# A change to a kernel

A Trainium2 kernel in raw Bass. Each change is traced through the code before it is run; then its result is given, and at the end why.

## The inputs

From the reference program:

~~~python
D_MODEL = 1024
BATCH = 1
SEQ = 256
DEPTH = 2
N_MIXERS = 2
N_NSA_LAYERS = (DEPTH + 1) // 2
N_HG_LAYERS = DEPTH // 2
EPS = 1e-6
ROPE_THETA = 10000.0
NSA_HEADS = 16
NSA_KV_GROUPS = 4
NSA_HPG = NSA_HEADS // NSA_KV_GROUPS
NSA_HEAD_DIM = D_MODEL // NSA_HEADS
NSA_Q_W = NSA_HEADS * NSA_HEAD_DIM
NSA_KV_W = NSA_KV_GROUPS * NSA_HEAD_DIM
NSA_IN = 2 * NSA_Q_W + 6 * NSA_KV_W + 3 * NSA_HEADS
CMP_BLOCK = 32
CMP_STRIDE = 16
CMP_HIDDEN = 4 * NSA_HEAD_DIM
SEL_BLOCK = 64
SEL_TOPK = 16
WINDOW = 512
NSA_QBLOCK = 128
HG_EXPAND = 128
HG_HEADS = D_MODEL // HG_EXPAND
HG_KDIM = HG_EXPAND
HG_VDIM = D_MODEL // HG_HEADS
HG_K_W = HG_HEADS * HG_KDIM
HG_V_W = HG_HEADS * HG_VDIM
HG_IN = 2 * HG_K_W + 2 * HG_V_W
HG_CHUNK = 64
kernel_name = "nsa_hgrn2_interleaved_hybrid"
_drawn_inputs = setup_inputs
def setup_inputs(seed: int = 0) -> dict:
    key = jax.random.key(seed)
    ks = jax.random.split(key, 16)
    nrm = lambda k, shape: jax.random.normal(k, shape, jnp.float32)
    w = lambda k, shape, fan_in: nrm(k, shape) * fan_in ** -0.5
    hd = NSA_HEAD_DIM
    return {
        "x": nrm(ks[0], (BATCH, SEQ, D_MODEL)),
        "norm_w": 1.0 + 0.01 * nrm(ks[1], (DEPTH, D_MODEL)),
        "nsa_w_in": w(ks[2], (N_NSA_LAYERS, D_MODEL, NSA_IN), D_MODEL),
        "nsa_pe_k": 0.02 * nrm(ks[3], (N_NSA_LAYERS, CMP_BLOCK, hd)),
        "nsa_pe_v": 0.02 * nrm(ks[4], (N_NSA_LAYERS, CMP_BLOCK, hd)),
        "nsa_wk1": w(ks[5], (N_NSA_LAYERS, CMP_BLOCK * hd, CMP_HIDDEN), CMP_BLOCK * hd),
        "nsa_wk2": w(ks[6], (N_NSA_LAYERS, CMP_HIDDEN, hd), CMP_HIDDEN),
        "nsa_wv1": w(ks[7], (N_NSA_LAYERS, CMP_BLOCK * hd, CMP_HIDDEN), CMP_BLOCK * hd),
        "nsa_wv2": w(ks[8], (N_NSA_LAYERS, CMP_HIDDEN, hd), CMP_HIDDEN),
        "nsa_w_out": w(ks[9], (N_NSA_LAYERS, NSA_Q_W, D_MODEL), NSA_Q_W),
        "hg_w_in": w(ks[10], (N_HG_LAYERS, D_MODEL, HG_IN), D_MODEL),
        "hg_lb_logits": 0.5 * nrm(ks[11], (DEPTH, HG_K_W)),
        "hg_norm": 1.0 + 0.01 * nrm(ks[12], (N_HG_LAYERS, HG_V_W)),
        "hg_w_out": w(ks[13], (N_HG_LAYERS, HG_V_W, D_MODEL), HG_V_W),
        "final_norm": 1.0 + 0.01 * nrm(ks[14], (D_MODEL,)),
    }
def setup_inputs(seed=0):
    import zlib
    import numpy as np
    out = dict(_drawn_inputs(seed))
    spreads = {}
    factors = {'norm_w': 6.819,
     'nsa_pe_k': 8.0,
     'nsa_pe_v': 32.893,
     'hg_norm': 60.462,
     'final_norm': 33.144}
    for name, (base, spread) in spreads.items():
        noise = np.random.default_rng([zlib.crc32(name.encode()), seed]).standard_normal(out[name].shape)
        drawn = base * np.exp(spread * noise) if base else spread * noise
        out[name] = __import__('jax').numpy.asarray(drawn.astype(out[name].dtype))
    for name, factor in factors.items():
        out[name] = (out[name] * factor).astype(out[name].dtype)
    return out
~~~

## The kernel

This version passes the check below. Parts that the changes do not touch are left out, as marked.

~~~python
from contextlib import ExitStack
import numpy as np
import concourse.bass as bass
from concourse import mybir
P = 128
D = 1024
S = 256
KT = D // P
TT = S // P
UW = 512
H, G, R, HD = 16, 4, 4, 64
CB, CS, NC, NP_ = 32, 16, 15, 32
CH = 256
HH = 8
EPS = 1e-6
NEG = -1e30
NQ = 4
IDLE = (5, 1)
LEVELS = [1, 2, 4, 8, 16, 32, 64]
F32 = mybir.dt.float32
FR = mybir.dt.float32r
BF16 = mybir.dt.bfloat16
U8 = mybir.dt.uint8
ALU = mybir.AluOpType
ACT = mybir.ActivationFunctionType
AX = mybir.AxisListType
NSA_Q, NSA_KC, NSA_KS, NSA_KW, NSA_GL, NSA_Z = 0, 1024, 1536, 2048, 2560, 2608
UNITS = [("nsa", NSA_KS), ("nsa", NSA_KC), ("nsa", NSA_KW), ("nsa", NSA_Q), ("nsa", NSA_Q + UW),
         ("nsa", NSA_Z), ("nsa", NSA_Z + UW), ("nsa_out", 0), ("nsa_out", UW),
         ("hg", 2048), ("hg", 2560), ("hg", 1024), ("hg", 0), ("hg", 1536), ("hg", 512),
         ("hg", 3072), ("hg", 3584), ("hg_out", 0), ("hg_out", UW)]
U_KS, U_KC, U_KW, U_Q0, U_Q1, U_Z0, U_Z1, U_O0, U_O1 = range(9)
V_V0, V_V1, V_F0, V_Q0, V_F1, V_Q1, V_Z0, V_Z1, V_O0, V_O1 = range(9, 19)
NRAW = 2
NS = 4
S_BANKS = (4, 5, 6, 3)
PT_BANKS = (7, 1)
ITEMS = [(0, gp, 2 * gp + g2, rp, None) for gp in range(2) for rp in range(2) for g2 in range(2)]
ITEMS += [(1, gp, 2 * gp + g2, rp, b) for gp in range(2) for rp in range(2) for b in range(2)
          for g2 in range(2)]
NI = len(ITEMS)
NPAIR = NI // 2
JOBS = [(i, gp) for i in range(2) for gp in range(2)]
PAIR_JOB = [JOBS.index(ITEMS[2 * m][:2]) for m in range(NPAIR)]
JOB_LAST = [max(m for m in range(NPAIR) if PAIR_JOB[m] == j) for j in range(4)]
Z_GROUPS = [("pb", u, m2) for u in (U_Z0, U_Z1) for m2 in range(2)]
Z_BANKS = (2, 3, 2, 0)
Z_LAG = 2
Z_ORDER = [(V_Z0, 0), (V_Z1, 0), (V_Z0, 1), (V_Z1, 1)]
STEPS_L = ["diag"] + LEVELS
BEFORE = (3, 2, 2, 3, 3, 2, 1)
AMONG = (6, 7, 8, 9, 10, 11)
ACT_TURNS = (6, 8, 9, 10, 12, 14, 16, 17, 18, 19, 20, 21)
def schedule():
    out = []
    def add(*step, banks=()):
        out.append((step, tuple(banks)))
    def pa(u, t, bank, slices=range(4)):
        for sl in slices:
            add("pa", u, t, sl, banks=(bank,))
    def pb(u, m2, bank, slices=range(4)):
        for sl in slices:
            add("pb", u, m2, sl, banks=(bank,))
    def stage(j):
        for half in range(2):
            add("stage", j, half, banks=(4 + half,))
# ... lines 67 to 103 left out
    fill += [(("pa", u, 0, sl), 2) for u in (U_O0, U_O1) for sl in range(4)]
    def filler(n):
        for _ in range(n):
            if fill:
                step, bank = fill.pop(0)
                add(*step, banks=(bank,))
    add("cmp2", 1, banks=(6,))
    stage(6)
    filler(BEFORE[0])
    add("sc", 0, banks=(7,))
    filler(BEFORE[1])
    stage(7)
    add("scT", 0, banks=(7,))
    filler(BEFORE[2])
    add("sc", 1, banks=(7,))
    filler(BEFORE[3])
    add("scT", 1, banks=(7,))
    filler(BEFORE[4])
    add("pcT", 0, banks=(7,))
    add("s", 0, banks=(S_BANKS[0],))
    filler(BEFORE[5])
    add("pcT", 1, banks=(1,))
    for n in range(1, NS):
        add("s", n, banks=(S_BANKS[n],))
    filler(BEFORE[6])
    for m in range(NPAIR):
        pair = (2 * m, 2 * m + 1)
        for n in pair:
            add("pt", n, banks=(PT_BANKS[n % 2],))
        for n in pair:
            if n + NS < NI:
                add("s", n + NS, banks=(S_BANKS[n % NS],))
        filler(AMONG.count(m))
        for c2 in range(2):
            if m:
                add("pv", m - 1, c2, banks=(0,))
    for c2 in range(2):
        add("pv", NPAIR - 1, c2, banks=(0,))
    filler(len(fill))
    pa(U_O0, 1, 4)
    pa(U_O1, 1, 5, range(0, 2))
    add("hT", 1, 0, 0, banks=(0,))
# ... lines 146 to 176 left out
    for step, bank in zs:
# ... lines 178 to 190 left out
def bank_key(step):
    if step[0] in ("pa", "pb"):
        return step[:3]
    if step[0] == "pv":
        return ("pv", PAIR_JOB[step[1]])
    return step
SCHEDULE = schedule()
# ... lines 198 to 200 left out
    for n, (step, banks) in enumerate(SCHEDULE):
# ... lines 202 to 211 left out
USES, LAST = bank_uses()
UNIT_FIRST, UNIT_LAST = {}, {}
# ... lines 214 to 217 left out
def split_places():
    places, before = ({}, {}), 0
    for u in range(2, len(UNITS)):
        free, used = UNIT_LAST[u - 2], UNIT_FIRST[u]
        for q in range(NQ):
            before = n = max(before, min(used - 1, free + SPREAD[u][q]))
            assert n < used
            places[0].setdefault(n, []).append((u, q))
            places[1].setdefault(min(used - 1, n + LAG.get(u, 2)), []).append((u, q))
    return places
FIRST_ORDER = (("w", 0), ("h", 0), ("h", 1), ("w", 1), ("h", 2), ("h", 3), ("w", 2), ("w", 3), ("h", 4), ("h", 5), ("w", 4),
               ("h", 6), ("h", 7), ("w", 5), ("w", 6), ("w", 7))
def split_count(u, kk):
    return kk + 1 if u == 0 else KT + NQ * (u - 1) + kk // 2 + 1
SPREAD = {U_KW: (3, 3, 4, 5), U_Q0: (9, 10, 11, 12), U_Q1: (5, 6, 7, 8), U_Z0: (6, 8, 10, 12),
          U_Z1: (3, 4, 9, 11), U_O0: (12, 18, 32, 39), U_O1: (32, 38, 46, 54), V_V0: (0, 0, 0, 2),
          V_V1: (0, 0, 1, 1), V_F0: (0, 0, 0, 0), V_Q0: (0, 0, 1, 3), V_F1: (0, 4, 4, 5),
          V_Q1: (1, 2, 2, 4), V_Z0: (0, 0, 2, 3), V_Z1: (3, 4, 11, 23), V_O0: (0, 3, 5, 8),
          V_O1: (4, 5, 5, 6)}
GATED_LAG = 2
LAG = {U_O0: 4, U_O1: 4}
SPLIT_HI_AT, SPLIT_LO_AT = split_places()
def program(nc, t_in, out):
    with ExitStack() as ctx:
        def sb(name, shape, dt=F32, scope=ctx):
            return scope.enter_context(nc.sbuf_tensor(name, shape, dt))
        raw = sb("raw", [P, NRAW, KT, UW])
# ... lines 245 to 247 left out
        h_hi = sb("h_hi", [P, KT, S], FR)
# ... lines 249 to 251 left out
        ident = sb("ident", [P, P])
# ... lines 253 to 271 left out
        gate = sb("gate", [P, TT, 48])
# ... lines 273 to 279 left out
        v_tok = sb("v_tok", [P, TT, 2, G, HD], F32, nsa)
        kc_pad = sb("kc_pad", [P, 2, G, P], FR, nsa)
        vc_bd = sb("vc_bd", [P, 2, P], F32, nsa)
        zT = sb("zT", [P, KT, S], F32, nsa)
# ... lines 284 to 303 left out
        prob_t = sb("prob_t", [P, 4, 512], F32, att)
        s_c = sb("s_c", [P, TT, 512], F32, att)
        p_ct = s_c
        xn_1 = p_ct[:].rearrange("p i c -> p (i c)")
        cst = sb("cst", [P, 2, 3, 16], F32, att)
        att.close()
        s_ct = prob_t[:, 3]
        nsa.close()
        hg = ExitStack()
        qa = sb("qa", [P, HH, S], F32, hg)
        kb = sb("kb", [P, HH, S], F32, hg)
        fg = sb("fg", [P, HH, S], F32, hg)
        ft = sb("ft", [P, HH, S], F32, hg)
# ... lines 317 to 324 left out
        bank = [ctx.enter_context(nc.psum_tensor(f"bank{b}", [P, 512], F32)) for b in range(8)]
        def sem(name):
            return ctx.enter_context(nc.semaphore(name))
# ... lines 328 to 347 left out
        idents = sem("idents")
# ... lines 349 to 372 left out
        gate_v = sem("gate_v")
        cmp_v = sem("cmp_v")
        cmp_exp = sem("cmp_exp")
        cmp_scaled = sem("cmp_scaled")
# ... lines 377 to 381 left out
        y_hi = sem("y_hi")
# ... lines 383 to 399 left out
        def wait_full(eng, key):
            b, k = USES[key]
            eng.wait_ge(filled[b], k + 1)
        def wait_taken(eng, key):
            b, k = USES[key]
            eng.wait_ge(drained[b], k + 1)
        def taken(key):
            return drained[USES[key][0]]
        def bk(key):
            return bank[USES[key][0]]
        def wait_residual(eng, u, t):
            wait_taken(eng, ("pa", u, t))
            wait_taken(eng, ("pa", u + 1, t))
        def wait_unit_used(eng, u):
            wait_full(eng, bank_key(SCHEDULE[UNIT_LAST[u]][0]))
        def wait_pv(eng, it):
            m = it // 2
            if m == JOB_LAST[PAIR_JOB[m]]:
                wait_full(eng, ("pv", PAIR_JOB[m]))
            else:
                eng.wait_ge(pv_done, m + 1 - sum(j < m for j in JOB_LAST))
        def z_rows(group):
            return zT[:, 2 * group:2 * group + 2].rearrange("p k s -> p (k s)")
        def bc(ap, n, at):
            shape = list(ap.shape)
            return ap.unsqueeze(at).broadcast_to(shape[:at] + [n] + shape[at:])
        def level_totals(s, hh):
            hs = slice(4 * hh, 4 * hh + 4)
            if s == 1:
                return fg[:, hs]
            at = S - 2 * S // s
            return ft[:, hs, at:at + S // s]
        def skipped(lv):
            return LEVELS[lv - 1] if lv and LEVELS[lv - 1] >= 16 else 0
        def totals(s, hh):
            return level_totals(s, hh).rearrange("p h (b u) -> p h b u", u=2)
        def scale_item(pool, it):
            pool.wait_ge(scale_d, it + 1)
            nb = 4 if ITEMS[it][0] == 0 else 2
            v = lambda ap: ap.rearrange("p (a b) -> p a b", a=nb)
            pb_ = prob[:, it % (NS + 1)]
            nc.gpsimd.tensor_tensor(v(pb_), v(pb_), bc(scl[:, it, 0:nb], 512 // nb, 2),
                                    ALU.mult).then_inc(scaled, 1)
        def split_parts(u, q):
            if u not in (U_Z0, U_Z1):
                sl = slice(2 * q, 2 * q + 2)
                return [(w_hi[:, u % 2, sl], raw[:, u % NRAW, sl], w_lo[:, u % 2, sl])]
            tile = lambda w, kk: w[:, u % 2, kk].rearrange("p (r g d) -> p r g d", r=R, d=HD)
            return [(tile(w_hi, kk), raw[:, u % NRAW, kk].rearrange("p (g r d) -> p r g d", r=R, d=HD), tile(w_lo, kk))
                    for kk in (2 * q, 2 * q + 1)]
        CONST_LOADS = [(rope_c[:], t_in["c_rope_c"]), (c_mask[:], t_in["c_mask"]),
                       (c_valid[:], t_in["c_valid"]), (tri, t_in["c_tri"]),
                       (pe_t[:], t_in["pe"]), (lbl[:], t_in["lb"]),
                       (w2[:, 0], t_in["w2k"].rearrange("(c p) d -> p c d", p=P)),
                       (w2[:, 1], t_in["w2v"].rearrange("(c p) d -> p c d", p=P))]
        N_CONST = len(CONST_LOADS)
        STAGE = [(U_KS, 0), (U_KS, 1), (U_KW, 0), (U_KW, 1), (U_Q0, 0), (U_Q0, 1), (U_Q1, 0), (U_Q1, 1)]
        block = ctx.enter_context(nc.Block())
        def load_w1(eng, kv):
            w = t_in["w1" + kv].rearrange("(a j d) h -> a d j h", a=2, d=HD)
            for a in range(2):
                eng.dma_start(w1[a * HD:(a + 1) * HD], w[a]).then_inc(w1_in["kv".index(kv)], 16)
        @block.sync
        def _(sp):
            sp.dma_start(x[:, 0], t_in["x"][0:P, :]).then_inc(x_in[0], 16)
            for u, (kind, col) in enumerate(UNITS):
# ... lines 466 to 477 left out
                if kind == "nsa_out":
                    w = w.rearrange("(gp g2 r d) n -> g2 d gp r n", gp=2, g2=2, r=R)
                    for g2 in range(2):
                        for gp in range(2):
                            sp.dma_start(dst[g2 * HD:(g2 + 1) * HD, gp * R:(gp + 1) * R], w[g2][:, gp]).then_inc(raw_in[u % NRAW], 16)
                    continue
                w = w.rearrange("(k p) n -> p k n", p=P)
# ... lines 485 to 499 left out
        def raw_count(u):
            return 16 * sum(4 if UNITS[m][0] == "nsa_out" else 2 for m in range(u % NRAW, u + 1, NRAW) if m >= NRAW)
        @block.tensor
        def _(pe):
            def mm(o, lhsT, rhs, start, stop):
                return nc.tensor.matmul(o, lhsT, rhs, start=start, stop=stop, skip_group_check=True)
            def parts(u, kk):
                pe.wait_ge(lo_done, split_count(u, kk))
            def act_ready(L, t, u):
                if u in (U_O0, U_O1):
                    pe.wait_ge(y_lo, 2 * t + 2)
                elif u in (V_O0, V_O1):
                    for q in range(2):
                        wait_taken(pe, ("yT", t, q))
                else:
                    for q in range(2 if L else 4):
                        wait_taken(pe, ("hT", L, t, q))
            for n, (step, banks) in enumerate(SCHEDULE):
# ... lines 518 to 629 left out
                elif kind == "sc":
                    i = step[1]
                    wait_taken(pe, ("kcT",))
                    for j in range(4 + i, 8, 2):
                        for half in range(2):
                            wait_taken(pe, ("stage", j, half))
                    for g in range(G):
                        for part in range(2):
                            m = mm(ps[:], kc_pad[:, part, g], q2[:, g * R:(g + 1) * R, i * P:(i + 1) * P],
                                   g == 0 and part == 0, g == G - 1 and part == 1)
                elif kind == "scT":
                    i = step[1]
                    wait_taken(pe, ("sc", i))
                    for r in range(R):
                        m = nc.tensor.transpose(ps[:, r * P:(r + 1) * P], s_ct[:, r * P:(r + 1) * P], ident[:])
                elif kind == "pcT":
                    i = step[1]
                    pe.wait_ge(cmp_scaled, i + 1)
                    for r in range(R):
                        m = nc.tensor.transpose(ps[:, r * P:(r + 1) * P], s_c[:, i, r * P:(r + 1) * P], ident[:])
                elif kind == "s":
                    i, gp, g, rp_, br = ITEMS[step[1]]
                    if step[1] == 0:
                        for half in range(2):
                            wait_taken(pe, ("stage", 7, half))
                        pe.wait_ge(idents, 3)
                    for r2 in range(2):
                        h = g * R + 2 * rp_ + r2
                        for part in range(2):
                            keys = k2[:, part, :, g, 0:P] if i == 0 else k2[:, part, br, g]
                            mm(ps[:, r2 * S:(r2 + 1) * S], q2[:, h, i * P:(i + 1) * P], keys, r2 == 0 and part == 0, False)
                    if i == 0:
# ... lines 662 to 666 left out
                    pe.wait_ge(scaled, it + 1)
                    for c in range(4):
                        m = nc.tensor.transpose(ps[:, c * P:(c + 1) * P], prob[:, it % (NS + 1), c * P:(c + 1) * P], ident[:])
                elif kind == "pv":
                    pair = (2 * step[1], 2 * step[1] + 1)
                    i, gp = ITEMS[pair[0]][:2]
                    if first:
                        wait_taken(pe, ("cmp2", 1))
                        wait_taken(pe, ("pcT", i))
                        mm(ps[:], vc_bd[:, gp], p_ct[:, i], True, False)
                    if step[2] == 0:
                        for it in pair:
                            wait_taken(pe, ("pt", it))
                    c2 = step[2]
                    for it in pair:
                        _, _, g, rp_, br = ITEMS[it]
                        vb, kt = (c2, 0) if i == 0 else (br, c2)
                        o = ps[(g % 2) * HD:(g % 2 + 1) * HD, rp_ * S:(rp_ + 1) * S].rearrange("p (r q) -> p r q", r=2)
                        probs = prob_t[:, it % 4].rearrange("p (r c q) -> p c r q", r=2, c=2)[:, c2]
                        m = mm(o, v_tok[:, kt, vb, g], probs, False, last_of_bank)
                elif kind == "lev":
                    _, lv, hh, c = step
                    if lv == 0:
                        for m2 in range(2):
                            wait_taken(pe, ("pb", (V_Q0, V_Q1)[hh], m2))
                        pe.wait_ge(k_lin, hh + 1)
# ... lines 693 to 731 left out
        HI_KEYS = [step for step, _ in SCHEDULE if step[0] == "yT" or step[:2] == ("hT", 1)]
        def squares(act, norm, t):
            unused = stg[:, 0].rearrange("p c q -> p (c q)") if norm == 0 else xn_1 if (norm, t) == (1, 0) else junk[:]
            nc.scalar.activation(unused, x[:, t], ACT.Square, accum_out=stat[:, norm, 0, t:t + 1]).then_inc(sumsq, 1)
            act.wait_ge(sumsq, TT * norm + t + 1)
            act.wait_ge(eps_set, 1)
            nc.scalar.activation(stat[:, norm, 1, t:t + 1], stat[:, norm, 0, t:t + 1], ACT.Sqrt,
                                 scale=1.0 / D, bias=eps_t[:]).then_inc(root, 1)
        @block.scalar
        def _(act):
            def split_hi(u, quarters=range(NQ)):
                if u >= 2:
                    wait_unit_used(act, u - 2)
                if u >= NRAW:
                    act.wait_ge(raw_in[u % NRAW], raw_count(u))
                for q in quarters:
                    if u == 1:
                        act.wait_ge(second_in[q // 2], 16)
                    for dst, src, _ in split_parts(u, q):
                        m = nc.scalar.activation(dst, src, ACT.Copy)
                    m.then_inc(hi_done, 1)
            def h0_hi_part(t, kk):
                wait_full(act, ("hT", 0, t, kk // 2))
                ps = bk(("hT", 0, t, kk // 2))
                nc.scalar.activation(h_hi[:, kk, t * P:(t + 1) * P], ps[:, kk % 2 * P:(kk % 2 + 1) * P], ACT.Copy,
                                     scale=g_cols[:, kk:kk + 1]).then_inc(h0_hi, 1)
            act.dma_start(ident[:], t_in["ident"]).then_inc(ident_in, 16)
            act.dma_start(g_rows[0:KT], t_in["norm_w"][0].rearrange("(k p) -> k p", p=P)).then_inc(g_cols_in, 16)
            act.wait_ge(eps_set, 1)
            nc.scalar.activation(rsum[:, 0, 0:1], eps_t[:], ACT.Sqrt).then_inc(act_step, 1)
            wait_taken(act, ("gc",))
            for n, (step, _) in enumerate(SCHEDULE):
                kind, key = step[0], bank_key(step)
                if LAST.get(key) == n:
                    ps = bk(key)
                    if step == ("hT", 0, 0, 0):
                        for what, kk in FIRST_ORDER:
                            if what == "h":
                                h0_hi_part(0, kk)
                            else:
                                act.wait_ge(first_in[kk // 2], 16)
                                nc.scalar.activation(w_hi[:, 0, kk], raw[:, 0, kk], ACT.Copy).then_inc(hi_done, 1)
                    elif step == ("hT", 0, 1, 0):
                        for kk in range(KT):
# ... lines 776 to 779 left out
                        split_hi(1)
                        nc.scalar.activation(ident_r[:], ident[:], ACT.Copy).then_inc(idents, 1)
                        nc.scalar.activation(ident_b[:], ident[:], ACT.Copy).then_inc(idents, 1)
                    elif kind == "yT" or (kind == "hT" and step[1] == 1):
                        t, q = (step[2], step[3]) if kind == "hT" else (step[1], step[2])
                        wait_full(act, key)
                        nc.scalar.activation(h_hi[:, 4 * q:4 * q + 4, t * P:(t + 1) * P],
                                             ps[:].rearrange("p (k s) -> p k s", k=4), ACT.Copy).then_inc(taken_hi, 1)
                    elif kind == "pa" and step[1] in (U_KS, U_KW, U_Q0, U_Q1):
                        j = STAGE.index(step[1:3])
                        if j >= 2:
                            wait_full(act, ("stage", j - 2, 1))
                        act.wait_ge(r_sum, j + 1)
                        if step[1] in (U_KS, U_KW):
                            nc.scalar.activation(stg[:, j % 2, 0:4].rearrange("p g (u d) -> p g u d", u=2),
                                                 bc(rp[:, 2, 0:G * HD].rearrange("p (g d) -> p g d", d=HD), 2, 2), ACT.Copy).then_inc(r_hi, 1)
                        else:
                            nc.scalar.activation(stg[:, j % 2, :, 0:HD], rp[:, 2].rearrange("p (h d) -> p h d", d=HD), ACT.Copy).then_inc(r_hi, 1)
                    elif kind == "stage":
                        _, j, half = step
# ... lines 800 to 803 left out
                        else:
                            h0 = 8 * (u - U_Q0) + 4 * half
                            dst = q2[:, h0:h0 + 4, t * P:(t + 1) * P]
                        nc.scalar.activation(dst, ps[:].rearrange("p (k s) -> p k s", k=4), ACT.Copy).then_inc(taken(key), 1)
                    elif kind == "cmp1":
                        if step[1]:
                            wait_full(act, ("cmpT", 0))
                        wait_full(act, key)
                        nc.scalar.activation(hid[:], ps[:, 0:CH], ACT.Copy).then_inc(taken(key), 1)
                        if step[1] == 0:
                            load_w1(act, "v")
# ... lines 815 to 822 left out
                    elif kind == "glT":
                        wait_full(act, key)
                        nc.scalar.activation(gate[:], ps[:, 0:TT * 48].rearrange("p (t c) -> p t c", t=TT), ACT.Copy).then_inc(taken(key), 1)
                    elif kind == "kcT":
                        act.wait_ge(zeros, 3)
# ... lines 828 to 830 left out
                                m = nc.scalar.activation(kc_pad[:, part, g, g * NP_:(g + 1) * NP_],
                                                         ps[:, part * P + g * NP_:part * P + (g + 1) * NP_], ACT.Copy)
                                if part == 1 and g == G - 1:
                                    m.then_inc(taken(key), 1)
                    elif kind == "sc":
                        wait_full(act, key)
                        nc.scalar.activation(s_ct, ps[:], ACT.Copy).then_inc(taken(key), 1)
                        if step[1] == 0:
                            act.wait_ge(lb_v, 1)
                            nc.scalar.activation(lb[:, 1:3], lb[:, 1:3], ACT.Exp).then_inc(lb_e, 1)
                    elif kind == "scT":
                        act.wait_ge(cmp_v, step[1] + 1)
                        nc.scalar.activation(s_c[:, step[1]], s_c[:, step[1]], ACT.Exp).then_inc(cmp_exp, 1)
                    elif kind == "pcT":
                        wait_full(act, key)
                        nc.scalar.activation(p_ct[:, step[1]], ps[:], ACT.Copy).then_inc(taken(key), 1)
                    elif kind == "pt" and step[1] in ACT_TURNS:
                        it = step[1]
                        wait_pv(act, it - 4)
                        wait_full(act, key)
                        nc.scalar.activation(prob_t[:, it % 4], ps[:], ACT.Copy).then_inc(taken(key), 1)
                    elif kind == "s":
                        it = step[1]
                        i = ITEMS[it][0]
                        if it >= NS + 1:
                            wait_full(act, ("pt", it - NS - 1))
                        act.wait_ge(rowmax, it + 1)
                        nb = 4 if i == 0 else 2
# ... lines 859 to 867 left out
                    elif kind == "pa" and step[1] in (V_V0, V_V1):
                        u, t = step[1], step[2]
                        wait_full(act, key)
                        nc.scalar.activation(v_hg[:, t, (u - V_V0) * UW:(u - V_V0 + 1) * UW], ps[:], ACT.Copy).then_inc(taken(key), 1)
                    elif kind == "pb" and step[1] in (V_F0, V_F1, V_Q0, V_Q1):
                        u, m2 = step[1], step[2]
# ... lines 874 to 885 left out
                        wait_full(act, key)
                        sq = fg[:].rearrange("p h s -> p (h s)")[:, o * 512:(o + 1) * 512]
                        nc.scalar.activation(sq, ps[:], ACT.Square).then_inc(o_sq, 1)
                        if hh == 1:
                            act.wait_ge(o_sum, 2 * c + 2)
                            nc.scalar.activation(ostat[:, c, 1], ostat[:, c, 0], ACT.Sqrt, scale=1.0 / P, bias=eps_t[:]).then_inc(o_root, 1)
                    elif kind == "pv":
                        i, gp = JOBS[key[1]]
                        half = (slice(None), slice(4 * gp, 4 * gp + 4), slice(i * P, (i + 1) * P))
                        wait_taken(act, key)
                        nc.scalar.activation(h_hi[half], zT[half], ACT.Copy).then_inc(y_hi, 1)
                    if key == ("pb", U_KC, 1):
                        act.wait_ge(wg_in, 16)
                        nc.scalar.activation(wg_hi[:], wg[:], ACT.Copy).then_inc(wg_hi_d, 1)
                        act.wait_ge(const_in, 16 * N_CONST)
                        nc.scalar.activation(tri_b[:], tri, ACT.Copy).then_inc(idents, 1)
                    if key == ("pb", V_F0, 0):
                        act.wait_ge(levels_in, 16)
                        nc.scalar.activation(l_mask[:].rearrange("p l q -> p (l q)"), l_land, ACT.Copy).then_inc(masks_cast, 1)
                    if key == ("pa", U_O1, 0):
                        wait_residual(act, U_O0, 0)
# ... lines 907 to 920 left out
                        t = step[2]
                        wait_taken(act, key)
                        nc.scalar.activation(junk[:, UW:D], x[:, t, UW:D], ACT.Square, accum_out=st(0)).then_inc(sumsq, 1)
                        act.wait_ge(sumsq, 2 * TT + t + 1)
                        act.wait_ge(act_step, 3 + 2 * t)
                        nc.scalar.activation(st(1), st(0), ACT.Sqrt, scale=1.0 / D, bias=st(4)).then_inc(root, 1)
                for u, q in SPLIT_HI_AT.get(n, []):
                    split_hi(u, [q])
        @block.vector
        def _(dve):
            steps = [0]
            def step_(ins):
                ins.then_inc(vec_step, 1)
                steps[0] += 1
            def settled():
                dve.wait_ge(vec_step, steps[0])
            V = nc.vector
            def split_lo(u, quarters=range(NQ)):
                for q in quarters:
                    dve.wait_ge(hi_done, split_count(u, 2 * q))
                    for hi, src, lo in split_parts(u, q):
                        m = V.tensor_tensor(lo, src, hi.bitcast(F32), ALU.subtract)
                    m.then_inc(lo_done, 1)
            def gated_lo(job):
                i, gp = JOBS[job]
                half = (slice(None), slice(4 * gp, 4 * gp + 4), slice(i * P, (i + 1) * P))
                dve.wait_ge(y_hi, job + 1)
                V.tensor_tensor(h_lo[half], zT[half], h_hi[half].bitcast(F32), ALU.subtract).then_inc(y_lo, 1)
            def norm(nrm, t, dst, g_n, sig):
                dve.wait_ge(root, TT * nrm + t + 1)
                V.reciprocal(stat[:, nrm, 2, t:t + 1], stat[:, nrm, 1, t:t + 1]).then_inc(rstd, 1)
                dve.wait_ge(rstd, TT * nrm + t + 1)
                dve.wait_ge(g_in[g_n], 16)
                V.scalar_tensor_tensor(dst, x[:, t], stat[:, nrm, 2, t:t + 1], g_row[:], ALU.mult, ALU.mult).then_inc(sig, 1)
            def item_scale(it):
                i, gp, g, rp_, br = ITEMS[it]
                nb = 4 if i == 0 else 2
                wait_taken(dve, ("s", it))
                V.reciprocal(rrec[:, it, 0:nb], rsum[:, it, 0:nb]).then_inc(recip_d, 1)
                dve.wait_ge(recip_d, it + 1)
                h0 = g * R + 2 * rp_
                gv = gate[:, i].rearrange("p (h b) -> p h b", b=3)[:, h0:h0 + 2]
                if i == 0:
                    V.tensor_tensor(scl[:, it].rearrange("p (r b) -> p r b", r=2), rrec[:, it].rearrange("p (r b) -> p r b", r=2),
                                    gv[:, :, 1:3], ALU.mult).then_inc(scale_d, 1)
                else:
                    V.tensor_tensor(scl[:, it, 0:2], rrec[:, it, 0:2], gv[:, :, 1 + br], ALU.mult).then_inc(scale_d, 1)
            V.memset(eps_t[:], EPS).then_inc(eps_set, 1)
            V.memset(rp[:, 0, 0:S], 0.0).then_inc(rp_zero, 1)
            V.memset(ones, 1.0).then_inc(ones_set, 1)
            V.memset(flat[HD:P, :, :, :, NC:CS], 0.0).then_inc(flat_zero, 1)
            dve.wait_ge(ident_in, 16)
            V.tensor_tensor(fold[:], ident[:, 0:HD], ident[:, HD:P], ALU.add).then_inc(fold_set, 1)
            wait_full(dve, ("gc",))
            V.tensor_copy(g_cols[:], bk(("gc",))[:, 0:KT]).then_inc(taken(("gc",)), 1)
            wait_taken(dve, ("gc",))
            def h0_lo_part(t, kk):
                hk = ("hT", 0, t, kk // 2)
                dve.wait_ge(h0_hi, KT * t + kk // 2 * 2 + 2)
                part = (slice(None), kk, slice(t * P, (t + 1) * P))
                m = V.scalar_tensor_tensor(h_lo[part], bk(hk)[:, kk % 2 * P:(kk % 2 + 1) * P], g_cols[:, kk:kk + 1],
                                           h_hi[part].bitcast(F32), ALU.mult, ALU.subtract)
                if kk % 2:
                    m.then_inc(taken(hk), 1)
            def rstd_diag(t):
                dve.wait_ge(root, t + 1)
                V.reciprocal(stat[:, 0, 2, t:t + 1], stat[:, 0, 1, t:t + 1]).then_inc(rstd, 1)
                dve.wait_ge(rstd, t + 1)
                dve.wait_ge(ident_in, 16)
                V.tensor_scalar(diag[:, t], ident[:], stat[:, 0, 2, t:t + 1], None, ALU.mult).then_inc(diag_set, 1)
            for n, (step, _) in enumerate(SCHEDULE):
                kind, key = step[0], bank_key(step)
                if LAST.get(key) == n:
# ... lines 994 to 1068 left out
                    elif kind == "pb" and step[1] in (U_Z0, U_Z1):
                        wait_full(dve, key)
                        both = lambda ap: ap.rearrange("p (j s) -> p j s", j=2)
                        V.tensor_tensor(both(z_rows(Z_GROUPS.index(key))), both(ps[:]), bc(rs_row, 2, 1), ALU.mult).then_inc(z_scaled, 1)
                    elif kind == "cmp2" and step[1] == 0:
                        wait_full(dve, key)
                        hf = HD // 2
                        dve.wait_ge(idents, 3)
                        step_(V.tensor_tensor(kcr[:, 0], ps[:, 0:HD], rope_c[:, 0], ALU.mult))
                        step_(V.tensor_tensor(kcr[:, 1, 0:hf], ps[:, hf:HD], rope_c[:, 1, 0:hf], ALU.mult))
# ... lines 1079 to 1085 left out
                        settled()
                        V.tensor_tensor(lo2, bc(kcr[:, 2], 2, 1), hi2.bitcast(F32), ALU.subtract).then_inc(kc_v, 1)
                    elif kind == "cmp2":
                        dve.wait_ge(zeros, 3)
# ... lines 1090 to 1094 left out
                    elif kind == "glT":
                        wait_taken(dve, key)
                        gc = gate[:].rearrange("p t (h b) -> p t h b", b=3)[:, :, :, 0]
                        V.tensor_tensor(gc, gc, bc(c_valid[:], H, 2), ALU.mult).then_inc(gate_v, 1)
                    elif kind == "scT":
                        i = step[1]
                        sc = s_c[:, i].rearrange("p (a n) -> p a n", n=NP_)
                        wait_full(dve, key)
                        V.tensor_tensor(sc, ps[:].rearrange("p (a n) -> p a n", n=NP_), bc(c_mask[:, i], H, 1), ALU.add).then_inc(taken(key), 1)
                        wait_taken(dve, key)
                        step_(V.tensor_reduce(cst[:, i, 0], sc, AX.X, ALU.max, negate=True))
                        settled()
                        V.tensor_tensor(sc, sc, bc(cst[:, i, 0], NP_, 2), ALU.add).then_inc(cmp_v, 1)
                        dve.wait_ge(cmp_exp, i + 1)
                        step_(V.tensor_reduce(cst[:, i, 1], sc, AX.X, ALU.add))
                        settled()
                        step_(V.reciprocal(cst[:, i, 2], cst[:, i, 1]))
                        settled()
                        dve.wait_ge(gate_v, 1)
                        gc = gate[:, i].rearrange("p (g r b) -> p r g b", g=G, b=3)[:, :, :, 0]
                        step_(V.tensor_tensor(cst[:, i, 0].rearrange("p (r g) -> p r g", g=G),
                                              cst[:, i, 2].rearrange("p (r g) -> p r g", g=G), gc, ALU.mult))
                        settled()
                        V.tensor_tensor(sc, sc, bc(cst[:, i, 0], NP_, 2), ALU.mult).then_inc(cmp_scaled, 1)
                    elif kind == "s":
                        it = step[1]
                        nb = 4 if ITEMS[it][0] == 0 else 2
                        wait_full(dve, key)
                        V.tensor_reduce(nmax[:, it, 0:nb], ps[:].rearrange("p (a b) -> p a b", a=nb), AX.X, ALU.max,
                                        negate=True).then_inc(rowmax, 1)
                        if it >= 1:
                            item_scale(it - 1)
                    elif kind == "pt":
# ... lines 1128 to 1130 left out
                        if it not in ACT_TURNS:
                            if it >= 4:
                                wait_pv(dve, it - 4)
                            wait_full(dve, key)
                            V.tensor_copy(prob_t[:, it % 4], ps[:]).then_inc(taken(key), 1)
                    elif kind == "pv":
                        job = key[1]
# ... lines 1138 to 1146 left out
                    elif kind == "pa" and step[1] in (U_O0, U_O1, V_O0, V_O1):
# ... lines 1148 to 1155 left out
                        if u == V_O1:
                            dve.wait_ge(root, TT * 2 + t + 1)
                            V.reciprocal(stat[:, 2, 2, t:t + 1], stat[:, 2, 1, t:t + 1]).then_inc(rstd, 1)
                            dve.wait_ge(rstd, TT * 2 + t + 1)
                            dve.wait_ge(x_g, 2 * t + 2)
# ... lines 1161 to 1171 left out
                    elif kind == "lev":
# ... lines 1173 to 1184 left out
                        if c == 1:
# ... lines 1186 to 1188 left out
                            else:
# ... lines 1190 to 1192 left out
                                else:
                                    dve.wait_ge(qa_up, 2 * (lv - 2) + hh + 1)
                                    dve.wait_ge(ft_up, 7 * hh + lv - 1)
                                V.tensor_tensor(half, half, bc(totals(s, hh)[:, :, :, 0], s, 3), ALU.mult).then_inc(qa_up, 1)
                    elif kind == "cross":
                        hh = step[1]
                        wait_full(dve, key)
                        V.tensor_copy(attx[:, 4 * hh:4 * hh + 4], ps[:].rearrange("p (h t) -> p h t", h=4)).then_inc(taken(key), 1)
                    elif kind == "o":
# ... lines 1202 to 1205 left out
                        dve.wait_ge(o_sq, o + 1)
                        V.tensor_reduce(ostat[:, c, 0, 4 * hh:4 * hh + 4], sq.rearrange("p (h v) -> p h v", h=4), AX.X, ALU.add).then_inc(o_sum, 1)
                        dve.wait_ge(z_g, Z_ORDER.index((V_Z0 + hh, c)) + 1)
                        V.tensor_tensor(ys, ps[:], z_hg[:, c, hh * UW:(hh + 1) * UW], ALU.mult).then_inc(taken(key), 1)
                        if hh == 1:
                            dve.wait_ge(o_root, c + 1)
                            V.reciprocal(ostat[:, c, 2], ostat[:, c, 1]).then_inc(o_rstd, 1)
                            dve.wait_ge(o_rstd, c + 1)
                            for half in range(2):
                                wait_taken(dve, ("o", c, half))
                                y4 = y_hg[:, c, half * UW:(half + 1) * UW].rearrange("p (h v) -> p h v", h=4)
                                V.tensor_tensor(y4, y4, bc(ostat[:, c, 2, 4 * half:4 * half + 4], P, 2), ALU.mult).then_inc(o_norm, 1)
                    if key == ("pa", V_V1, 1):
                        dve.wait_ge(lb_e, 1)
# ... lines 1220 to 1225 left out
                            step_(ins())
                            settled()
                    if key == ("pa", U_O1, 0):
                        norm(1, 0, xn_1, 2, normed)
                    if key == ("pa", U_O1, 1):
                        norm(1, 1, y_hg[:, 1], 2, normed)
                for job in range(3):
                    if n == LAST[("pv", job)] + GATED_LAG:
                        gated_lo(job)
                for group, zk in enumerate(Z_GROUPS):
                    if n == LAST[zk] + Z_LAG:
                        dve.wait_ge(z_tanh, group + 1)
                        V.scalar_tensor_tensor(z_rows(group), bk(zk)[:], 1.0, z_rows(group), ALU.add, ALU.mult).then_inc(taken(zk), 1)
                for u, q in SPLIT_LO_AT.get(n, []):
                    split_lo(u, [q])
        @block.gpsimd
        def _(pool):
            GP = nc.gpsimd
            row = lambda ap: ap.unsqueeze(0).broadcast_to([P, D])
            GP.memset(hidT[:], 0.0).then_inc(zeros, 1)
            GP.memset(kc_pad[:].bitcast(F32), 0.0).then_inc(zeros, 1)
            GP.memset(vc_bd[:], 0.0).then_inc(zeros, 1)
            for n, (step, _) in enumerate(SCHEDULE):
                kind, key = step[0], bank_key(step)
# ... lines 1250 to 1314 left out
def shape_constants():
    f = np.float32
    half = HD // 2
    inv = (f(10000.0) ** (-np.arange(half, dtype=f) / f(half))).astype(f)
    def table(pos, scale):
        ang = pos.astype(f)[:, None] * inv[None, :]
        co, si = np.cos(ang), np.sin(ang)
        return np.concatenate([co, co], 1) * f(scale), np.concatenate([-si, si], 1) * f(scale)
# ... lines 1323 to 1328 left out
    rope_c = np.tile(np.stack(c, 1), (G, 1, 1)).astype(f)
# ... lines 1330 to 1338 left out
def kernel(x, norm_w, nsa_w_in, nsa_pe_k, nsa_pe_v, nsa_wk1, nsa_wk2, nsa_wv1, nsa_wv2, nsa_w_out,
# ... lines 1340 to 1355 left out
    t_in = {k[3:]: nc.dram_tensor(k, v.shape, mybir.dt.from_np(v.dtype), kind="ExternalInput").ap() for k, v in arrays.items()}
    t_in["ident"] = t_in["c_ident"]
    out = nc.dram_tensor("out", (S, D), F32, kind="ExternalOutput").ap()
# ... lines 1359 to 1362 left out
~~~

## The check

Each version is built for the chip and then run in the instruction-level simulator with its race detector on. The run must end, and the outputs must be finite and agree with the reference within bounds. A version can fail by a data race, a semaphore race, a deadlock, NaN or inf, wrong values, a read of memory that it has not written, or a refusal by the build. The simulator fills memory that was never written with NaN and refuses most reads of bytes that still belong to an earlier tile.

## Change 1, to the kernel above

~~~diff
--- before.py
+++ after.py
@@ -33,7 +33,7 @@
 V_V0, V_V1, V_F0, V_Q0, V_F1, V_Q1, V_Z0, V_Z1, V_O0, V_O1 = range(9, 19)
 NRAW = 2
 NS = 4
-S_BANKS = (4, 5, 6, 3)
+S_BANKS = (6, 3, 4, 5)
 PT_BANKS = (7, 1)
 ITEMS = [(0, gp, 2 * gp + g2, rp, None) for gp in range(2) for rp in range(2) for g2 in range(2)]
 ITEMS += [(1, gp, 2 * gp + g2, rp, b) for gp in range(2) for rp in range(2) for b in range(2)
@@ -44,12 +44,12 @@
 PAIR_JOB = [JOBS.index(ITEMS[2 * m][:2]) for m in range(NPAIR)]
 JOB_LAST = [max(m for m in range(NPAIR) if PAIR_JOB[m] == j) for j in range(4)]
 Z_GROUPS = [("pb", u, m2) for u in (U_Z0, U_Z1) for m2 in range(2)]
-Z_BANKS = (2, 3, 2, 0)
+Z_BANKS = (2, 2, 2, 2)
 Z_LAG = 2
 Z_ORDER = [(V_Z0, 0), (V_Z1, 0), (V_Z0, 1), (V_Z1, 1)]
 STEPS_L = ["diag"] + LEVELS
-BEFORE = (3, 2, 2, 3, 3, 2, 1)
-AMONG = (6, 7, 8, 9, 10, 11)
+AMONG = (0, 0, 1, 1, 2, 2, 3, 3, 4, 4, 5, 6, 7, 8, 9, 10, 12, 14, 16, 18, 20, 22)
+COMPRESSED = {0: ((("pcT", 0), 7),), 4: ((("sc", 1), 7),), 5: ((("scT", 1), 1),), 7: ((("pcT", 1), 1),)}
 ACT_TURNS = (6, 8, 9, 10, 12, 14, 16, 17, 18, 19, 20, 21)
 def schedule():
     out = []
@@ -109,34 +109,25 @@
                 add(*step, banks=(bank,))
     add("cmp2", 1, banks=(6,))
     stage(6)
-    filler(BEFORE[0])
+    filler(3)
+    add("s", 0, banks=(S_BANKS[0],))
+    add("s", 1, banks=(S_BANKS[1],))
     add("sc", 0, banks=(7,))
-    filler(BEFORE[1])
     stage(7)
-    add("scT", 0, banks=(7,))
-    filler(BEFORE[2])
-    add("sc", 1, banks=(7,))
-    filler(BEFORE[3])
-    add("scT", 1, banks=(7,))
-    filler(BEFORE[4])
-    add("pcT", 0, banks=(7,))
-    add("s", 0, banks=(S_BANKS[0],))
-    filler(BEFORE[5])
-    add("pcT", 1, banks=(1,))
-    for n in range(1, NS):
-        add("s", n, banks=(S_BANKS[n],))
-    filler(BEFORE[6])
+    filler(1)
+    add("scT", 0, banks=(1,))
+    add("s", 2, banks=(S_BANKS[2],))
+    add("s", 3, banks=(S_BANKS[3],))
     for m in range(NPAIR):
-        pair = (2 * m, 2 * m + 1)
-        for n in pair:
+        for n in (2 * m, 2 * m + 1):
             add("pt", n, banks=(PT_BANKS[n % 2],))
-        for n in pair:
             if n + NS < NI:
                 add("s", n + NS, banks=(S_BANKS[n % NS],))
-        filler(AMONG.count(m))
-        for c2 in range(2):
-            if m:
-                add("pv", m - 1, c2, banks=(0,))
+            if n >= 2:
+                add("pv", m - 1, n % 2, banks=(0,))
+            for step, bank in COMPRESSED.get(n, ()):
+                add(*step, banks=(bank,))
+            filler(AMONG.count(n))
     for c2 in range(2):
         add("pv", NPAIR - 1, c2, banks=(0,))
     filler(len(fill))
@@ -307,7 +298,6 @@
         xn_1 = p_ct[:].rearrange("p i c -> p (i c)")
         cst = sb("cst", [P, 2, 3, 16], F32, att)
         att.close()
-        s_ct = prob_t[:, 3]
         nsa.close()
         hg = ExitStack()
         qa = sb("qa", [P, HH, S], F32, hg)
@@ -453,6 +443,7 @@
                        (w2[:, 0], t_in["w2k"].rearrange("(c p) d -> p c d", p=P)),
                        (w2[:, 1], t_in["w2v"].rearrange("(c p) d -> p c d", p=P))]
         N_CONST = len(CONST_LOADS)
+        STAGED = {0: 4, 4: 6, 8: 7}
         STAGE = [(U_KS, 0), (U_KS, 1), (U_KW, 0), (U_KW, 1), (U_Q0, 0), (U_Q0, 1), (U_Q1, 0), (U_Q1, 1)]
         block = ctx.enter_context(nc.Block())
         def load_w1(eng, kv):
@@ -641,7 +632,7 @@
                     i = step[1]
                     wait_taken(pe, ("sc", i))
                     for r in range(R):
-                        m = nc.tensor.transpose(ps[:, r * P:(r + 1) * P], s_ct[:, r * P:(r + 1) * P], ident[:])
+                        m = nc.tensor.transpose(ps[:, r * P:(r + 1) * P], s_c[:, i, r * P:(r + 1) * P], ident[:])
                 elif kind == "pcT":
                     i = step[1]
                     pe.wait_ge(cmp_scaled, i + 1)
@@ -650,9 +641,10 @@
                 elif kind == "s":
                     i, gp, g, rp_, br = ITEMS[step[1]]
                     if step[1] == 0:
+                        pe.wait_ge(idents, 3)
+                    if step[1] in STAGED:
                         for half in range(2):
-                            wait_taken(pe, ("stage", 7, half))
-                        pe.wait_ge(idents, 3)
+                            wait_taken(pe, ("stage", STAGED[step[1]], half))
                     for r2 in range(2):
                         h = g * R + 2 * rp_ + r2
                         for part in range(2):
@@ -670,10 +662,6 @@
                 elif kind == "pv":
                     pair = (2 * step[1], 2 * step[1] + 1)
                     i, gp = ITEMS[pair[0]][:2]
-                    if first:
-                        wait_taken(pe, ("cmp2", 1))
-                        wait_taken(pe, ("pcT", i))
-                        mm(ps[:], vc_bd[:, gp], p_ct[:, i], True, False)
                     if step[2] == 0:
                         for it in pair:
                             wait_taken(pe, ("pt", it))
@@ -683,7 +671,11 @@
                         vb, kt = (c2, 0) if i == 0 else (br, c2)
                         o = ps[(g % 2) * HD:(g % 2 + 1) * HD, rp_ * S:(rp_ + 1) * S].rearrange("p (r q) -> p r q", r=2)
                         probs = prob_t[:, it % 4].rearrange("p (r c q) -> p c r q", r=2, c=2)[:, c2]
-                        m = mm(o, v_tok[:, kt, vb, g], probs, False, last_of_bank)
+                        m = mm(o, v_tok[:, kt, vb, g], probs, first, False)
+                    if last_of_bank:
+                        wait_taken(pe, ("cmp2", 1))
+                        wait_taken(pe, ("pcT", i))
+                        m = mm(ps[:], vc_bd[:, gp], p_ct[:, i], False, True)
                 elif kind == "lev":
                     _, lv, hh, c = step
                     if lv == 0:
@@ -834,7 +826,7 @@
                                     m.then_inc(taken(key), 1)
                     elif kind == "sc":
                         wait_full(act, key)
-                        nc.scalar.activation(s_ct, ps[:], ACT.Copy).then_inc(taken(key), 1)
+                        nc.scalar.activation(s_c[:, step[1]], ps[:], ACT.Copy).then_inc(taken(key), 1)
                         if step[1] == 0:
                             act.wait_ge(lb_v, 1)
                             nc.scalar.activation(lb[:, 1:3], lb[:, 1:3], ACT.Exp).then_inc(lb_e, 1)
~~~

### Trace

**1. The diff, hunk by hunk.**
- `S_BANKS` becomes (6,3,4,5). It sets the PSUM banks of the "s" steps.
- `Z_BANKS` becomes all 2. The four z groups share bank 2.
- `BEFORE` is removed, `AMONG` now has 22 entries counted by item `n`, and `COMPRESSED` is new (sc/scT/pcT in banks 7 and 1).
- `schedule()`: s 0 and s 1 move before sc 0, pv is interleaved per item, and the fillers move.
- `s_ct` is removed. sc now writes `s_c[:, i]` and scT reads it.
- `STAGED` is new. "s" waits on stage 4, 6 or 7 at items 0, 4 and 8.
- pv: the `vc_bd`/`p_ct` matmul moves from first in the bank to last, with its two waits. The first `v_tok` matmuls now carry `start=first`.

**2. Start flags in pv.** Could a second start clear the other item's partial sum? Pair 0 is items 0 and 1, with g = 0 and 1, so the outputs are `ps[0:64]` and `ps[64:128]`. In every pair of `ITEMS`, `g2` runs innermost, so this holds for all 12 pairs. The Trainium skill's PSUM page says a first matmul clears the bits of the whole bank, but only in the quadrants it writes. The starts therefore touch quadrants 0-1 and 2-3 separately. Columns 256-511 of rp = 1 find clear bits and overwrite. The final `mm(ps[:], vc_bd[:, gp], p_ct[:, i], False, True)` adds everywhere, since both column halves have been written by then. The arithmetic is sound.

**3. s_c in place of s_ct.** ACT writes `s_c[:, i]`, and PE's scT waits `wait_taken(pe, ("sc", i))`. DVE overwrites after `wait_full(dve, key)` of scT, so PE has finished reading. Exp waits `cmp_v`, pcT waits `cmp_scaled`, and ACT's `p_ct` write waits pcT full. For i = 0 and i = 1 the slices are disjoint. The chain is ordered.

**4. STAGED.** Items 0-3 are g 0 and 1, heads 0-7, i = 0, which is (U_Q0, 0) = stage 4. Items 4-7 use heads 8-15, stage 6. Items from 8 on have i = 1; stage 7 is waited for, and stage 5 precedes it on ACT's queue and in PE's earlier waits. Both halves are waited for. `idents` is still waited for at item 0. Nothing is lost here.

**5. Gate at the earlier s 1.** `item_scale(0)` reads `gate`. DVE itself must have passed glT before scT 0, which waits `gate_v`. The position of glT lies in left-out lines of `schedule`; since no printed line up to scT 0 holds it, it comes before s 1. What shares memory with `prob`, now first written before sc 0, is left out as well.

**6. Shared bank 2 for z.** Does PE wait for a drain that DVE only reaches after a blocked PE step? DVE drains group k at `LAST[zk] + Z_LAG`, after handling that index's own step. Number the filler steps f1, f2, ... and take the fill as opening with four groups of four. f1-f3 come before s 0, f4 after stage 7, f5-f6 at n=0, f7-f8 at n=1, f9-f10 at n=2, f11-f12 at n=3, f13-f14 at n=4, f15 at n=5, f16 at n=6. The groups end at f4, f8, f12 and f16. After f8 come pt 2 (+1), s 6 (+2), pv(0,0), then f9. DVE's index +2 needs only s 6, which PE issues before f9. After f12 come pt 4, s 8, pv(1,0), sc 1, f13. No cycle arises here.

**7. The output-projection filler.** After the z steps the fill holds `(("pa", u, 0, sl), 2) for u in (U_O0, U_O1)`, eight steps. What does PE wait for at the first? `act_ready` has `pe.wait_ge(y_lo, 2 * t + 2)`, so for t = 0 it needs `y_lo` >= 2. `y_lo` rises in `gated_lo(job)`, which waits `y_hi` >= job + 1. ACT raises `y_hi` at pv's last step of each job, after `wait_taken(act, key)`. So jobs 0 and 1 must be complete.

`JOBS` 0 and 1 are i = 0: pairs 0-1 and 2-3, hence `JOB_LAST` = 1 and 3. In the new loop `add("pv", m - 1, n % 2)` puts pv(3,0) at n=8 and pv(3,1) at n=9.

**8. Where f17 falls.** Four fillers precede the loop. `AMONG` gives two each for n = 0..4 (total 14), then one each for n = 5 and n = 6 (total 16), then one at n=7 (f17). `Z_GROUPS` has 4 groups, and `pb` has 4 slices each, so there are 16 z steps. f17 is then `("pa", U_O0, 0, 0)` at n=7, before pt 8, pt 9 and pv(3,1). PE issues in program order. It would stop at f17 for `y_lo` >= 2, and only pv(3,1), later in the same stream, can lead to that value.

Is 16 the right count, given that the list's start is left out? The old `BEFORE` sums to 3+2+2+3+3+2+1 = 16, exactly the z steps ahead of the loop. Old z group 3 was in bank 0, which pv takes from m=1, so all z steps had to lie within those 16. The old f17 came at m=6, after pv(3) at m=4. A few unseen steps between z and U_O0 would be needed to save the new order: two or more, so that the first `pa` falls at n=9 after pv(3,1). The printed lines show none. The new total of 26 filler slots against 16 + 8 = 24 is harmless, since `if fill:` guards it.

**9. Lifetime of p_ct.** The moved matmul now reads `p_ct[:, 1]` for job 3 at pv(11,1), after the loop. `xn_1` is a view of the same bytes. `norm(1, 0, xn_1, 2, normed)` and `squares` for (1, 0) write it once `("pa", U_O1, 0)` is done. f24 falls at n=18, and even f26 falls at n=22, both before pv(11,1). In the old code job 3 read `p_ct` at pv(8,0), in m=9, before the fill ended. The printed waits in `norm` (`root`, `rstd`, `g_in`) do not involve pv. Even with two unseen filler steps, this would overwrite data still needed.

**10. Bank sequence of COMPRESSED.** Bank 7 runs sc 0, pt 0, pcT 0, pt 2, pt 4, sc 1, pt 6. Bank 1 runs scT 0, pt 1, pt 3, pt 5, scT 1, pt 7, pcT 1. ACT and DVE follow the same order, and pcT 0 precedes job 0's final use at n=5. This holds.

**11. Weighing.** Two faults stand. The first met is at n=7: PE is expected to stop on `y_lo` >= 2 ahead of its own pv(3,1), a certain hang if the fill opens with the 16 z steps, as the old counts indicate. The second, the `xn_1`/`p_ct` overwrite, would come later. The forecast is a deadlock.

Verdict before the run: it deadlocks (chance of passing: 7 in 100).

### Result

The version failed with a data race.

~~~text
RaceCondition: Single-core race (core 0)
WRITE(h_hi) without proper synchronization with prior op READ(h_hi) which is PE instruction #727, but this WRITE is only synchronized with PE instructions through #720.
Prior Instruction I-1254 :  PE Matmult out=[dt.float32@bank2_set+256:[[512, 128], [1, 256]]] in=[dt.float32r@h_hi_set:[[2048, 128], [1, 256]], dt.float32r@w_lo_set+384:[[8192, 128], [1, 128]]] start_tensor_calc=False stop_tensor_calc=False tile_size=(128, 128) tile_position=(0, 0) 
Current Instruction I-3266 : ACT Activation wait:S[drained0]>=4 out=[dt.float32r@h_hi_set:[[2048, 128], [256, 4], [1, 128]]] in=[dt.float32@zT_set:[[2048, 128], [256, 4], [1, 128]], 0, 1, 0] func=ActivationFunctionType.Copy  update:S[y_hi]++1
~~~

## Trying a fix

ACT instruction I-3266 writes job 0's `h_hi[half]` after `drained0` >= 4, which covers PE only through #720. PE #727 still reads `h_hi` with `w_lo` columns from 384 into bank 2, columns from 256: the last z group, ("pb", U_Z1, 1). Four fillers come before the loop and ten at n = 0 to 4, so the new `AMONG` likely puts z steps 15 and 16 at n = 5 and 6, after pv(1,1), the end of job 0. Step 15's reads of `h_hi` must be ordered before job 0's copy. The same line puts f17, which needs `y_lo` >= 2, before pv(3,1), and f24 before pv(11,1), whose `p_ct` bytes `xn_1` overwrites: steps 8 and 9 of the trace. Re-timing `AMONG` mends all three; an added wait on ACT would let z read gated values or stall PE.

~~~diff
--- before.py
+++ after.py
@@ -49,5 +49,5 @@
 Z_ORDER = [(V_Z0, 0), (V_Z1, 0), (V_Z0, 1), (V_Z1, 1)]
 STEPS_L = ["diag"] + LEVELS
-AMONG = (0, 0, 1, 1, 2, 2, 3, 3, 4, 4, 5, 6, 7, 8, 9, 10, 12, 14, 16, 18, 20, 22)
+AMONG = (0, 0, 1, 1, 2, 2, 3, 3, 4, 4, 4, 4, 10, 12, 14, 16, 18, 20, 22)
 COMPRESSED = {0: ((("pcT", 0), 7),), 4: ((("sc", 1), 7),), 5: ((("scT", 1), 1),), 7: ((("pcT", 1), 1),)}
 ACT_TURNS = (6, 8, 9, 10, 12, 14, 16, 17, 18, 19, 20, 21)
~~~

All sixteen z steps now precede pv(1,1), so the drain of job 0 orders their reads. f17 falls at n = 10, behind pt 10, s 14 and pv(4,0); `GATED_LAG` needs only the first two. Seven output steps fit in the loop and f24 follows pv(11,1), before `xn_1` is written. The split places move with the schedule and stay clamped below first use. The risk is an unseen filler or a reuse of `vc_bd` bytes; a pass is likely. Chance of passing: 80 in 100.

The patched version passed the check.

The pass confirms that the new order is free of the race and ends; the patched version was not run on a chip. It cures the fault and gives up z and output steps between n = 5 and 9. The count of sixteen rests on left-out lines. "an added wait on ACT would let z read gated values" is false: `wait_full(act, Z_GROUPS[-1])` before the copy would hold it back. So the z steps need not precede pv(1,1) if that wait is added, though by the counts of step 8 the wait alone would leave f17 waiting ahead of pv(3,1). No run tested f17 or f24 alone.

## Why change 1 failed

Reusing a buffer needs an order after its last read. Bank 0's drain proves that pv finished, but says nothing of z matmuls issued after it. Before the change, `BEFORE` put the z steps ahead of every pv, so PE's program order protected the reads.

A chip is exposed too: the Trainium skill's overview page says engines synchronise only through semaphores, so gated values could replace activations that z still reads.

The trace in hindsight. No step asked who overwrites `h_hi` while z fillers still read it. Step 7 followed `y_hi` as a signal: "ACT raises `y_hi` at pv's last step of each job, after `wait_taken(act, key)`". It did not look at the write that carries the increment.

Step 6 already had f15 at n=5 and f16 at n=6, and step 10 had job 0's final use at n=5; the printed loop puts that pv(1,1) ahead of the filler of n=5. Step 8 noted that the old sixteen came before the loop, but used it only for the hang.

Step 11 ranked the n=7 hang as first met; the unordered write belongs to n=5. The counts behind the hang and behind step 9's `xn_1` fault still hold, but the failing run stopped before either. In the patched version f17 falls at n=10, after pv(3,1), and f24 after pv(11,1), so by those counts it has neither.

To carry over. When a change moves steps past others, list every buffer those steps read and check that each later overwriter is still ordered after the last of those reads. A wait on a result serves only where that result still comes after the reads.
